# A change to a kernel

A Trainium2 kernel in Tile. Each change is traced through the code before it is run; then its result is given, and at the end why.

## The inputs

From the reference program:

~~~python
D_MODEL = 2048
BATCH = 1
SEQ = 256
DEPTH = 1
D_PLE = 256
D_MIX = D_MODEL
POOL_WIDTH = D_MIX // 2
POOL_GROUPS = 4
POOL_GC = POOL_WIDTH // POOL_GROUPS
POOL_WINDOWS = (2, 4, 8, 16)
ATTN_HEADS = 8
HEAD_DIM = 128
ATTN_WIDTH = ATTN_HEADS * HEAD_DIM
IDX_HEADS = 16
IDX_DIM = 64
TOPK_MAX = 256
N_BUCKETS = 32
MAX_DISTANCE = 128
D_FF = 5632
CONV_WIDTH = 3
Q_BLOCK = 128
EPS = 1e-6
IN_SIZES = (POOL_WIDTH, ATTN_WIDTH, ATTN_WIDTH, ATTN_WIDTH,
            IDX_HEADS * IDX_DIM, IDX_DIM, IDX_HEADS)
D_IN = sum(IN_SIZES)
kernel_name = "hymba_pool_dsa_convffn_ple"
_drawn_inputs = setup_inputs
def setup_inputs(seed: int = 0) -> dict:
    key = jax.random.key(seed)
    ks = jax.random.split(key, 20)
    f32 = jnp.float32
    nrm = lambda k, shape, scale: jax.random.normal(k, shape, f32) * scale
    return {
        "x": nrm(ks[0], (BATCH, SEQ, D_MODEL), 1.0),
        "p": nrm(ks[1], (DEPTH, BATCH, SEQ, D_PLE), 1.0),
        "g_mix": 1.0 + nrm(ks[2], (DEPTH, D_MODEL), 0.02),
        "w_in": nrm(ks[3], (DEPTH, D_MODEL, D_IN), D_MODEL ** -0.5),
        "w_pool": nrm(ks[4], (DEPTH, POOL_GROUPS, POOL_GC, POOL_GC), POOL_GC ** -0.5),
        "pool_scale": 1.0 + nrm(ks[5], (DEPTH, POOL_WIDTH), 0.02),
        "rel_bias": nrm(ks[6], (N_BUCKETS, ATTN_HEADS), 0.5),
        "w_out": nrm(ks[7], (DEPTH, D_MIX, D_MODEL), D_MIX ** -0.5),
        "g_ffn": 1.0 + nrm(ks[8], (DEPTH, D_MODEL), 0.02),
        "w_up": nrm(ks[9], (DEPTH, D_MODEL, 2 * D_FF), D_MODEL ** -0.5),
        "conv_w": 1.0 / CONV_WIDTH + nrm(ks[10], (DEPTH, CONV_WIDTH, 2 * D_FF), 0.2),
        "conv_b": nrm(ks[11], (DEPTH, 2 * D_FF), 0.01),
        "w_down": nrm(ks[12], (DEPTH, D_FF, D_MODEL), D_FF ** -0.5),
        "g_ple": 1.0 + nrm(ks[13], (DEPTH, D_MODEL), 0.02),
        "w_ple_gate": nrm(ks[14], (DEPTH, D_MODEL, D_MODEL), D_MODEL ** -0.5),
        "w_ple_proj": nrm(ks[15], (DEPTH, D_PLE, D_MODEL), D_PLE ** -0.5),
        "g_final": 1.0 + nrm(ks[16], (D_MODEL,), 0.02),
    }
def setup_inputs(seed=0):
    import zlib
    import numpy as np
    out = dict(_drawn_inputs(seed))
    spreads = {}
    factors = {'g_mix': 2.865,
     'pool_scale': 5.534,
     'g_ffn': 8.0,
     'conv_b': 22.703,
     'g_ple': 64.0,
     'g_final': 8.433}
    for name, (base, spread) in spreads.items():
        noise = np.random.default_rng([zlib.crc32(name.encode()), seed]).standard_normal(out[name].shape)
        drawn = base * np.exp(spread * noise) if base else spread * noise
        out[name] = __import__('jax').numpy.asarray(drawn.astype(out[name].dtype))
    for name, factor in factors.items():
        out[name] = (out[name] * factor).astype(out[name].dtype)
    return out
~~~

## The kernel

This version passes the check below.

~~~python
import math
from contextlib import ExitStack
import numpy as np
import concourse.bass as bass
import concourse.tile as tile
from concourse import mybir
from concourse._compat import with_exitstack
F32 = mybir.dt.float32
F32R = mybir.dt.float32r
AF = mybir.ActivationFunctionType
OP = mybir.AluOpType
AX = mybir.AxisListType
PSUM = bass.MemoryType.PSUM
DRAM = bass.MemoryType.DRAM
P = 128
S = 256
D = 2048
KT = D // P
NH = 8
IH = 16
FF = 5632
NF = FF // P
EPS = 1e-6
WINDOWS = (2, 4, 8, 16)
TOPK = 64
NEG = -3.0e38
BIG = 1.0e30
PAD = 16
C_GMIX, C_GFFN, C_GPLE, C_PS, C_CONV = 0, 16, 32, 48, 56
N_PRM = C_CONV + 2 * NF * 4
K_ACC0, K_ACC1, K_PEN0, K_PEN1, K_OH, K_INV = 0, 128, 384, 512, 768, 1152
N_CST = K_INV + 4 * PAD
@with_exitstack
def layer(ctx: ExitStack, tc: tile.TileContext, a: dict):
    nc = tc.nc
    V, A, T, G = nc.vector, nc.scalar, nc.tensor, nc.gpsimd
    cst = ctx.enter_context(tc.tile_pool(name="cst", bufs=1))
    wraw = ctx.enter_context(tc.tile_pool(name="wraw", bufs=4))
    whi = ctx.enter_context(tc.tile_pool(name="whi", bufs=3))
    wlo = ctx.enter_context(tc.tile_pool(name="wlo", bufs=3))
    tmp = ctx.enter_context(tc.tile_pool(name="tmp", bufs=2))
    dram = ctx.enter_context(tc.tile_pool(name="dram", bufs=1, space=DRAM))
    acc = ctx.enter_context(tc.tile_pool(name="acc", bufs=4, space=PSUM))
    aux = ctx.enter_context(tc.tile_pool(name="aux", bufs=4, space=PSUM))
    def unit(src, n=1024, keep=None):
        raw = wraw.tile([P, 1024], F32, name="raw")
        nc.sync.dma_start(raw[:, :n], src)
        hi = (keep or whi).tile([P, 1024], F32R, name="hi", bufs=8 if keep else None)
        A.copy(hi[:, :n], raw[:, :n])
        lo = (keep or wlo).tile([P, 1024], F32R, name="lo", bufs=8 if keep else None)
        V.tensor_sub(lo[:, :n], raw[:, :n], hi[:, :n].bitcast(F32))
        return hi, lo
    prm = cst.tile([P, N_PRM], F32, name="prm")
    nc.scalar.dma_start(prm, a["prm"])
    ident = cst.tile([P, P], F32, name="ident")
    nc.scalar.dma_start(ident, a["ident"])
    x = cst.tile([P, 2, D], F32, name="x")
    hT = cst.tile([P, KT, 2 * S], F32R, name="hT")
    rbc = cst.tile([P, S], F32, name="rbc")
    mhalf = cst.tile([P, 2], F32, name="mhalf")
    G.memset(mhalf, -0.5)
    NU = 4
    ub = cst.tile([P, NU, S + 2], F32, name="ub")
    G.memset(ub[:, :, 0:2], 0.0)
    def split(dst_hi, dst_lo, src, scale=None):
        if scale is None:
            A.copy(dst_hi, src)
            V.tensor_sub(dst_lo, src, dst_hi.bitcast(F32))
        else:
            A.activation(dst_hi, src, AF.Copy, scale=scale)
            V.scalar_tensor_tensor(dst_lo, src, scale, dst_hi.bitcast(F32),
                                   op0=OP.mult, op1=OP.subtract)
    def rstd_col(ssq, name):
        n = ssq.shape[1]
        ms = tmp.tile([P, n], F32, name="ms")
        V.tensor_scalar(ms, ssq, 1.0 / D, EPS, op0=OP.mult, op1=OP.add)
        return rstd_of(ms, name)
    def rstd_of(ms, name):
        n = ms.shape[1]
        r0 = tmp.tile([P, n], F32, name="r0")
        G.tensor_tensor(r0, ms, mhalf[:, :n], op=OP.pow)
        r1 = tmp.tile([P, n], F32, name="r1")
        V.tensor_mul(r1, r0, r0)
        V.scalar_tensor_tensor(r1, r1, -0.5, ms, op0=OP.mult, op1=OP.mult)
        r = cst.tile([P, n], F32, name=name)
        V.scalar_tensor_tensor(r, r1, 1.5, r0, op0=OP.add, op1=OP.mult)
        return r
    def rstd_rows(r):
        ps = aux.tile([P, 512], F32, name="ps")
        for t in range(2):
            T.matmul(ps[:, t * P:(t + 1) * P], r[:, t:t + 1].to_broadcast([P, P]), ident,
                     start=True, stop=True)
        V.tensor_copy(rbc, ps[:, :S])
    def cm_matmul(ps, hi, lo, act, kts, m, first, last, w0=0):
        for i, kt in enumerate(kts):
            w = slice(w0 + i * m, w0 + (i + 1) * m)
            T.matmul(ps[:m, :], hi[:, w], act[:, kt, :],
                     start=first and i == 0, stop=False)
            T.matmul(ps[:m, :S], lo[:, w], act[:, kt, :S],
                     start=False, stop=last and i == len(kts) - 1)
    def cm_tile(src, c, m=P):
        ps = acc.tile([P, 512], F32, name="pa")
        n = 8 * m
        for h in range(2):
            hi, lo = unit(src[c][:, h * n:(h + 1) * n], n)
            cm_matmul(ps, hi, lo, hT, range(8 * h, 8 * h + 8), m, h == 0, h == 1)
        return ps
    def cm_evict(dst, ps, p0=0, p1=P, rows=None):
        b = tmp.tile([P, S], F32, name="eb", bufs=3)
        A.copy(b[p0:p1], ps[p0:p1, S:])
        V.tensor_add(b[p0:p1], ps[p0:p1, :S], b[p0:p1])
        V.tensor_mul(dst, b[p0:p1], rbc[p0:p1])
    def tm_matmul(pss, hi, lo, act, kts, first, last, toks=(0, 1), n=512, w0=0):
        for i, kt in enumerate(kts):
            w = slice(w0 + i * n, w0 + (i + 1) * n)
            for t in toks:
                xh = act[:, kt, t * P:(t + 1) * P]
                xl = act[:, kt, S + t * P:S + (t + 1) * P]
                T.matmul(pss[t][:, :n], xh, hi[:, w], start=first and i == 0, stop=False)
                T.matmul(pss[t][:, :n], xh, lo[:, w], start=False, stop=False)
                T.matmul(pss[t][:, :n], xl, hi[:, w], start=False,
                         stop=last and i == len(kts) - 1)
    def to_hT(n, gcol):
        for kp in range(2):
            ps = aux.tile([P, 512], F32, name="ps")
            for j in range(2):
                kt = 4 * n + 2 * kp + j
                for t in range(2):
                    T.transpose(ps[:, j * S + t * P:j * S + (t + 1) * P],
                                x[:, t, kt * P:(kt + 1) * P], ident)
            for j in range(2):
                kt = 4 * n + 2 * kp + j
                split(hT[:, kt, :S], hT[:, kt, S:], ps[:, j * S:(j + 1) * S],
                      prm[:, gcol + kt:gcol + kt + 1])
    def add_residual(n, pss, ssq):
        for t in range(2):
            xs = x[:, t, n * 512:(n + 1) * 512]
            V.tensor_add(xs, pss[t], xs)
            sq = tmp.tile([P, 512], F32, name="sq")
            A.activation(sq, xs, AF.Square, accum_out=ssq[:, t, n:n + 1])
    def sum4(ssq):
        s = tmp.tile([P, 2], F32, name="s4")
        V.tensor_reduce(s, ssq, axis=AX.X, op=OP.add)
        return s
    ssq_f = cst.tile([P, 2, 4], F32, name="ssq_f")
    ssq_p = cst.tile([P, 2, 4], F32, name="ssq_p")
    with ExitStack() as c1:
        ar = c1.enter_context(tc.tile_pool(name="ar", bufs=1))
        catP = ar.tile([P, 8, 2 * S], F32R, name="catP")
        xr = [ar.tile([P, 8, S], F32, name="xr0", tag="tb"),
              ar.tile([P, 8, S], F32, name="xr1", tag="L1")]
        cc = ar.tile([P, N_CST], F32, name="cc")
        rb = ar.tile([32, NH], F32, name="rb")
        ssq0 = tmp.tile([P, 2, 4], F32, name="ssq0")
        ps_kw = aux.tile([P, 512], F32, name="ps")
        ps_qi = [acc.tile([P, 512], F32, name="pa") for _ in range(4)]
        for kt in range(KT):
            if kt < 2 or kt % 2 == 0:
                k1 = kt + 1 if kt < 2 else kt + 2
                nc.sync.dma_start(xr[kt // 8][:, kt % 8:(k1 - 1) % 8 + 1, :],
                                  a["xT"][:, kt:k1, :])
            hi, lo = unit(a["w_first"][kt], 592)
            split(hT[:, kt, :S], hT[:, kt, S:], xr[kt // 8][:, kt % 8, :],
                  prm[:, C_GMIX + kt:C_GMIX + kt + 1])
            cm_matmul(ps_kw, hi, lo, hT, (kt,), 80, kt == 0, kt == KT - 1, 512)
            for j in range(4):
                cm_matmul(ps_qi[j], hi, lo, hT, (kt,), P, kt == 0, kt == KT - 1, j * P)
            if kt in (6, 7):
                nc.sync.dma_start(x[:, kt - 6, :], a["x"][kt - 6])
            if kt >= 12:
                for t in range(2):
                    c = kt - 12
                    sq = tmp.tile([P, 512], F32, name="sq")
                    A.activation(sq, x[:, t, c * 512:(c + 1) * 512], AF.Square,
                                 accum_out=ssq0[:, t, c:c + 1])
        nc.scalar.dma_start(cc, a["cst"])
        nc.scalar.dma_start(rb, a["rel_bias"])
        r_mix = rstd_col(sum4(ssq0), "r_mix")
        rstd_rows(r_mix)
        kx = ar.tile([P, S], F32, name="kx")
        cm_evict(kx[0:64], ps_kw, 0, 64)
        nc.scalar.dma_start(kx[64:128], kx[0:64])
        wxT = ar.tile([P, S], F32, name="wxT")
        cm_evict(wxT[64:80], ps_kw, 64, 80)
        wx = ar.tile([P, 2, IH], F32, name="wx")
        def head_weights():
            psw = aux.tile([P, 512], F32, name="ps")
            for t in range(2):
                T.transpose(psw[:, t * IH:(t + 1) * IH], wxT[64:80, t * P:(t + 1) * P],
                            ident[64:80, 64:80])
            V.tensor_copy(wx, psw[:, :2 * IH])
        s0 = [cc[:, K_ACC0:K_ACC0 + P], cc[:, K_ACC1:K_ACC1 + S]]
        sc = [ar.tile([P, P], F32, name="sc0"), ar.tile([P, S], F32, name="sc1")]
        def query(ps):
            qx = ar.tile([P, S], F32, name="qx", bufs=5)
            cm_evict(qx, ps)
            return qx
        def score(j, qx):
            pds = [aux.tile([P, 512], F32, name="ps") for _ in range(2)]
            for e in range(2):
                q0 = slice(64 * e, 64 * e + 64)
                T.matmul(pds[e][:, :P], qx[q0, :P], kx[q0, :P], start=True, stop=True)
                T.matmul(pds[e][:, P:P + S], qx[q0, P:], kx[q0, :], start=True, stop=True)
            for e in range(2):
                h = 2 * j + e
                rl = ar.tile([P, 384], F32, name="rl", bufs=2)
                A.activation(rl, pds[e][:, :384], AF.Relu, scale=1.0 / 32.0)
                for t in range(2):
                    src = s0[t] if h == 0 else sc[t]
                    V.scalar_tensor_tensor(sc[t], rl[:, :P] if t == 0 else rl[:, P:],
                                           wx[:, t, h:h + 1], src, op0=OP.mult, op1=OP.add)
        qxs = [query(ps) for ps in ps_qi]
        qk = ar.tile([P, 2 * NH, S], F32, name="qk", tag="qkA")
        def qk_tile(j):
            cm_evict(qk[:, j, :], cm_tile(a["w_qk"], j))
        for j in range(4, IH // 2):
            ps = cm_tile(a["w_qi"], j - 4)
            qxs.append(query(ps))
            if j == 4:
                head_weights()
            score(j - 4, qxs[j - 4])
        for j in range(4):
            qk_tile(j)
            score(j + 4, qxs[j + 4])
        one = ar.tile([P, S], F32, name="one")
        G.memset(one, 1.0)
        m8, wk, cur = [], [], list(sc)
        for t in range(2):
            m8.append(ar.tile([P, 8], F32, name=f"m8{t}"))
            wk.append(ar.tile([P, P * (t + 1)], F32, name=f"wk{t}"))
        def topk_round(r, t):
            V.max(out=m8[t], in_=cur[t])
            if r < TOPK // 8 - 1:
                V.match_replace(out=wk[t], in_to_replace=m8[t], in_values=cur[t], imm_value=NEG)
                cur[t] = wk[t]
        def penalty(t):
            n = P * (t + 1)
            thr = m8[t][:, 7:8]
            gt = ar.tile([P, n], F32, name=f"gt{t}")
            cnt = ar.tile([P, 1], F32, name=f"cnt{t}")
            V.tensor_scalar(gt, sc[t], thr, None, op0=OP.is_gt, op1=OP.add, accum_out=cnt)
            need = ar.tile([P, 1], F32, name=f"need{t}")
            V.tensor_scalar(need, cnt, -1.0, float(TOPK), op0=OP.mult, op1=OP.add)
            eq = ar.tile([P, n], F32, name=f"eq{t}")
            V.tensor_scalar(eq, sc[t], thr, None, op0=OP.is_equal)
            V.tensor_tensor_scan(wk[t], one[:, :n], eq, 0.0, op0=OP.mult, op1=OP.add)
            V.scalar_tensor_tensor(eq, wk[t], need, eq, op0=OP.is_le, op1=OP.mult)
            V.tensor_add(gt, gt, eq)
            pn = ar.tile([P, n], F32, name=f"pen{t}")
            k0 = K_PEN0 if t == 0 else K_PEN1
            V.scalar_tensor_tensor(pn, gt, BIG, cc[:, k0:k0 + n], op0=OP.mult, op1=OP.add)
            return pn
        for r in range(TOPK // 8):
            qk_tile(4 + r)
            for t in range(2):
                topk_round(r, t)
        pen = []
        for t in range(2):
            qk_tile(12 + t)
            pen.append(penalty(t))
        for j in range(14, 16):
            qk_tile(j)
        psb = aux.tile([P, 512], F32, name="ps")
        T.matmul(psb[:NH, :384], rb, cc[:32, K_OH:K_OH + 384], start=True, stop=True)
        bv = ar.tile([NH, 384], F32, name="bv")
        V.tensor_copy(bv, psb[:NH, :384])
        bd = dram.tile([NH, P, 384], F32, name="bd")
        nc.scalar.dma_start(bd, bv[:, None, :].to_broadcast([NH, P, 384]))
        tb = ar.tile([P, NH, S], F32, name="tb", tag="tb")
        nc.scalar.dma_start(tb, bass.AP(tensor=bd.tensor, offset=bd.offset + 127,
                                        ap=[[383, P], [P * 384, NH], [1, S]]))
        L = [ar.tile([P, NH, P], F32, name="L0"), ar.tile([P, NH, S], F32, name="L1", tag="L1")]
        nm, sm = [], []
        for t in range(2):
            nm.append(ar.tile([P, NH], F32, name=f"nm{t}"))
            sm.append(ar.tile([P, NH], F32, name=f"sm{t}"))
        def logits(t):
            n = P * (t + 1)
            hb = 512 // n
            for h0 in range(0, NH, hb):
                pl = aux.tile([P, 512], F32, name="ps")
                for h in range(h0, h0 + hb):
                    T.matmul(pl[:, (h - h0) * n:(h - h0 + 1) * n],
                             qk[:, h, t * P:(t + 1) * P], qk[:, NH + h, :n],
                             start=True, stop=True)
                hs = slice(h0, h0 + hb)
                V.scalar_tensor_tensor(L[t][:, hs, :],
                                       pl.rearrange("p (h s) -> p h s", s=n), P ** -0.5,
                                       tb[:, hs, S - n:], op0=OP.mult, op1=OP.add)
        def softmax(t, hs):
            n = P * (t + 1)
            Lh = L[t][:, hs, :]
            V.tensor_add(Lh, Lh, pen[t][:, None, :].to_broadcast([P, hs.stop - hs.start, n]))
            V.tensor_reduce(nm[t][:, hs], Lh, axis=AX.X, op=OP.max, negate=True)
            for h in range(hs.start, hs.stop):
                A.activation(L[t][:, h, :], L[t][:, h, :], AF.Exp, bias=nm[t][:, h:h + 1],
                             accum_out=sm[t][:, h:h + 1])
            V.reciprocal(sm[t][:, hs], sm[t][:, hs])
            for h in range(hs.start, hs.stop):
                V.tensor_scalar(L[t][:, h, :], L[t][:, h, :], sm[t][:, h:h + 1], None,
                                op0=OP.mult)
        v = ar.tile([P, 2, NH * P], F32, name="v")
        for n in range(2):
            pss = [acc.tile([P, 512], F32, name="pa") for _ in range(2)]
            for g in range(8):
                hi, lo = unit(a["w_v"][n][:, g * 1024:(g + 1) * 1024])
                tm_matmul(pss, hi, lo, hT, (2 * g, 2 * g + 1), g == 0, g == 7)
                if n == 0 and g < 2:
                    logits(g)
                elif n == 0 and g >= 4:
                    softmax(0, slice(2 * (g - 4), 2 * (g - 4) + 2))
                elif n == 1 and g % 2 == 0:
                    softmax(1, slice(g, g + 2))
            for t in range(2):
                A.activation(v[:, t, n * 512:(n + 1) * 512], pss[t], AF.Copy,
                             scale=r_mix[:, t:t + 1])
        catA = ar.tile([P, NH, 2 * S], F32R, name="catA", tag="qkA")
        def transposed(h):
            pt = ar.tile([P, 2, 384], F32, name="pt", bufs=2)
            for e in range(2):
                pp = aux.tile([P, 512], F32, name="ps")
                T.transpose(pp[:, :P], L[0][:, h + e, :], ident)
                T.transpose(pp[:, P:S], L[1][:, h + e, :P], ident)
                T.transpose(pp[:, S:384], L[1][:, h + e, P:], ident)
                A.copy(pt[:, e, :], pp[:, :384])
            return pt
        def attend(h, pt):
            po = aux.tile([P, 512], F32, name="ps")
            for e in range(2):
                vs = slice((h + e) * P, (h + e + 1) * P)
                T.matmul(po[:, e * S:(e + 1) * S], v[:, 0, vs], pt[:, e, :S],
                         start=e == 0, stop=False, skip_group_check=True)
                T.matmul(po[:, e * S + P:(e + 1) * S], v[:, 1, vs], pt[:, e, S:],
                         start=False, stop=e == 1, skip_group_check=True)
            po2 = po.rearrange("p (e s) -> p e s", s=S)
            split(catA[:, h:h + 2, :S], catA[:, h:h + 2, S:], po2)
        pw = ar.tile([P, 4, 2, 2 * P], F32, name="pw", tag="tb")
        nc.scalar.dma_start(pw, a["w_pool"])
        def pooled(g, u):
            cur, w = u, 1
            while w < WINDOWS[g]:
                nx = ar.tile([P, 2, PAD + S], F32, name="pn", bufs=2)
                if 2 * w < WINDOWS[g]:
                    G.memset(nx[:, :, :PAD], 0.0)
                V.tensor_add(nx[:, :, PAD:], cur[:, :, PAD:], cur[:, :, PAD - w:PAD + S - w])
                cur, w = nx, 2 * w
            pl = ar.tile([P, 2, S], F32, name="pl", bufs=2)
            inv = cc[:, K_INV + g * PAD:K_INV + (g + 1) * PAD]
            V.tensor_mul(cur[:, :, PAD:2 * PAD], cur[:, :, PAD:2 * PAD],
                         inv[:, None, :].to_broadcast([P, 2, PAD]))
            V.scalar_tensor_tensor(pl, cur[:, :, PAD:], 1.0 / WINDOWS[g], u[:, :, PAD:],
                                   op0=OP.mult, op1=OP.subtract)
            return pl
        def pool_map(g, pl):
            po = aux.tile([P, 512], F32, name="ps")
            for d in range(2):
                for c in range(2):
                    T.matmul(po[:, d * S:(d + 1) * S], pw[:, g, c, d * P:(d + 1) * P],
                             pl[:, c, :], start=c == 0, stop=c == 1)
            for d in range(2):
                kt = 2 * g + d
                split(catP[:, kt, :S], catP[:, kt, S:], po[:, d * S:(d + 1) * S],
                      prm[:, C_PS + kt:C_PS + kt + 1])
        done = []
        for i, g in enumerate((3, 2, 1, 0)):
            u = ar.tile([P, 2, PAD + S], F32, name="pu", bufs=2)
            G.memset(u[:, :, :PAD], 0.0)
            for j in range(2):
                cm_evict(u[:, j, PAD:], cm_tile(a["w_u"], 2 * g + j))
                if j == 0:
                    pt = transposed(2 * i)
                else:
                    attend(2 * i, pt)
                    if done:
                        pool_map(*done.pop())
            done.append((g, pooled(g, u)))
        def out_units(n, pss, gs, first, last):
            for i, g in enumerate(gs):
                hi, lo = unit(a["w_out"][n][:, g * 1024:(g + 1) * 1024])
                act, k0 = (catP, 2 * g) if g < 4 else (catA, 2 * g - 8)
                tm_matmul(pss, hi, lo, act, (k0, k0 + 1), first and i == 0,
                          last and i == len(gs) - 1)
        def out_done(n, pss):
            add_residual(n, pss, ssq_f)
            to_hT(n, C_GFFN)
        for n in range(4):
            pss = [acc.tile([P, 512], F32, name="pa") for _ in range(2)]
            out_units(n, pss, (4, 5, 6), True, False)
            if n == 0:
                pool_map(*done.pop())
            out_units(n, pss, (7, 3, 2, 1, 0), False, True)
            out_done(n, pss)
    pin = ctx.enter_context(tc.tile_pool(name="pin", bufs=1))
    pr = pin.tile([P, 2, S], F32, name="pr")
    nc.scalar.dma_start(pr, a["pT"])
    pT = pin.tile([P, 2, 2 * S], F32R, name="pT")
    split(pT[:, :, :S], pT[:, :, S:], pr)
    with ExitStack() as c2:
        far = c2.enter_context(tc.tile_pool(name="far", bufs=1))
        aT = far.tile([P, NF, 2 * S], F32R, name="aT")
        r_ffn = rstd_col(sum4(ssq_f), "r_ffn")
        rstd_rows(r_ffn)
        nu = 0
        def conv(ps, c):
            nonlocal nu
            u = ub[:, nu % NU, :]
            nu += 1
            cm_evict(u[:, 2:], ps)
            k = C_CONV + 4 * c
            t = far.tile([P, S], F32, name="cv", bufs=4)
            A.activation(t, u[:, 2:], AF.Identity, bias=prm[:, k + 3:k + 4],
                         scale=prm[:, k + 2:k + 3])
            V.scalar_tensor_tensor(t, u[:, 1:S + 1], prm[:, k + 1:k + 2], t,
                                   op0=OP.mult, op1=OP.add)
            V.scalar_tensor_tensor(t, u[:, :S], prm[:, k:k + 1], t, op0=OP.mult, op1=OP.add)
            return t
        def up_pair(c, ps2):
            ts = [conv(ps2[e], 2 * c + e) for e in range(2)]
            A.activation(ts[0], ts[0], AF.Silu)
            V.tensor_mul(ts[0], ts[0], ts[1])
            split(aT[:, c, :S], aT[:, c, S:], ts[0])
        ps2 = [acc.tile([P, 512], F32, name="pa") for _ in range(2)]
        for h in range(2):
            for e in range(2):
                hi, lo = unit(a["w_up"][e][:, h * 1024:(h + 1) * 1024])
                cm_matmul(ps2[e], hi, lo, hT, range(8 * h, 8 * h + 8), P, h == 0, h == 1)
        up_pair(0, ps2)
        for c in range(1, NF):
            up_pair(c, [cm_tile(a["w_up"], 2 * c + e) for e in range(2)])
        for n in range(4):
            pss = [acc.tile([P, 512], F32, name="pa") for _ in range(2)]
            for g in range(NF // 2):
                hi, lo = unit(a["w_down"][n][:, g * 1024:(g + 1) * 1024])
                tm_matmul(pss, hi, lo, aT, (2 * g, 2 * g + 1), g == 0, g == NF // 2 - 1)
            add_residual(n, pss, ssq_p)
            to_hT(n, C_GPLE)
    with ExitStack() as c3:
        gar = c3.enter_context(tc.tile_pool(name="gar", bufs=1))
        pps = {}
        def project(n):
            pps[n] = [aux.tile([P, 512], F32, name="ps") for _ in range(2)]
            hi, lo = unit(a["w_pp"][n])
            tm_matmul(pps[n], hi, lo, pT, (0, 1), True, True)
        project(0)
        gf = gar.tile([P, D], F32, name="gf")
        nc.scalar.dma_start(gf, bass.AP(tensor=a["g_final"].tensor, offset=a["g_final"].offset,
                                        ap=[[0, P], [1, D]]))
        r_ple = rstd_col(sum4(ssq_p), "r_ple")
        gx = gar.tile([P, 2, D], F32, name="gx")
        ssq_o = gar.tile([P, 2, 5], F32, name="ssq_o")
        seen = gar.tile([P, 2], F32, name="seen")
        def finish(t, c0, n, pp, pg, slot):
            xs = x[:, t, c0:c0 + n]
            sg = gar.tile([P, 512], F32, name="sg", bufs=3)
            A.activation(sg[:, :n], pg, AF.Sigmoid, scale=r_ple[:, t:t + 1])
            V.tensor_mul(sg[:, :n], pp, sg[:, :n])
            V.tensor_add(xs, xs, sg[:, :n])
            sq = tmp.tile([P, 512], F32, name="sq")
            A.activation(sq[:, :n], xs, AF.Square, accum_out=ssq_o[:, t, slot:slot + 1])
            V.tensor_mul(gx[:, t, c0:c0 + n], xs, gf[:, c0:c0 + n])
        def store(t, slots):
            ms = gar.tile([P, 1], F32, name=f"ms{t}")
            V.tensor_scalar(ms, ssq_o[:, t, slots - 1:slots], seen[:, t:t + 1], 1.0 / D,
                            op0=OP.add, op1=OP.mult)
            r = rstd_of(ms, f"r_o{t}")
            for h in range(4):
                sl = gx[:, t, h * 512:(h + 1) * 512]
                if h % 2 == 0:
                    V.tensor_scalar(sl, sl, r, None, op0=OP.mult)
                else:
                    A.activation(sl, sl, AF.Copy, scale=r)
                eng = nc.sync if h % 2 == 0 else nc.scalar
                eng.dma_start(a["out"][t * P:(t + 1) * P, h * 512:(h + 1) * 512], sl)
        def sum_seen(t, slots):
            V.tensor_reduce(seen[:, t:t + 1], ssq_o[:, t, :slots - 1], axis=AX.X, op=OP.add)
            V.tensor_scalar(seen[:, t:t + 1], seen[:, t:t + 1], EPS * D, None, op0=OP.add)
        for n in range(3):
            pgs = [acc.tile([P, 512], F32, name="pa") for _ in range(2)]
            for g in range(8):
                hi, lo = unit(a["w_pg"][n][:, g * 1024:(g + 1) * 1024])
                tm_matmul(pgs, hi, lo, hT, (2 * g, 2 * g + 1), g == 0, g == 7)
                if g == 5:
                    project(n + 1)
            for t in range(2):
                finish(t, n * 512, 512, pps[n][t], pgs[t], n)
        sum_seen(0, 4)
        pgs = [acc.tile([P, 512], F32, name="pa") for _ in range(3)]
        ws = []
        for g in range(8):
            ws.append(unit(a["w_pg"][3][:, g * 1024:(g + 1) * 1024], keep=gar))
            tm_matmul(pgs, *ws[g], hT, (2 * g, 2 * g + 1), g == 0, g == 7, toks=(0,))
        finish(0, 1536, 512, pps[3][0], pgs[0], 3)
        store(0, 4)
        for c in range(2):
            for g in range(8):
                for i in range(2):
                    tm_matmul([None, pgs[1 + c][:, :S]], *ws[g], hT, (2 * g + i,), g + i == 0,
                              g + i == 8, toks=(1,), n=S, w0=i * 512 + c * S)
            finish(1, 1536 + c * S, S, pps[3][1][:, c * S:(c + 1) * S], pgs[1 + c][:, :S], 3 + c)
            if c == 0:
                sum_seen(1, 5)
        store(1, 5)
def _cm(w):
    k, c = w.shape
    return np.ascontiguousarray(
        w.reshape(k // P, P, c // P, P).transpose(2, 1, 0, 3).reshape(c // P, P, k))
def _tm(w, n=512):
    k, c = w.shape
    return np.ascontiguousarray(
        w.reshape(k // P, P, c // n, n).transpose(2, 1, 0, 3).reshape(c // n, P, k // P * n))
def _col(g):
    return np.asarray(g).reshape(-1, P).T
def _buckets():
    d = np.arange(S)
    big = 16 + np.floor(np.log(np.maximum(d, 1) / 16.0) / math.log(8.0) * 16 + 1e-9).astype(int)
    return np.where(d < 16, d, np.minimum(big, 31))
def _constants():
    c = np.zeros((P, N_CST), np.float32)
    p = np.arange(P)[:, None]
    s = np.arange(S)[None]
    c[:, K_ACC0:K_ACC0 + P] = np.where(s[:, :P] <= p, 0, NEG)
    c[:, K_ACC1:K_ACC1 + S] = np.where(s <= p + P, 0, NEG)
    c[:, K_PEN0:K_PEN0 + P] = np.where(s[:, :P] <= p, -BIG, -2 * BIG)
    c[:, K_PEN1:K_PEN1 + S] = np.where(s <= p + P, -BIG, -2 * BIG)
    b = _buckets()
    for i in range(384):
        c[b[max(255 - i, 0)], K_OH + i] = 1.0
    for g, w in enumerate(WINDOWS):
        c[:, K_INV + g * PAD:K_INV + (g + 1) * PAD] = (
            w / np.minimum(np.arange(PAD) + 1, w)).astype(np.float32)
    return c
def kernel(**inputs):
    import concourse.bacc as bacc
    from concourse.bass_utils import run_bass_kernel_spmd
    i = {k: np.asarray(v) for k, v in inputs.items()}
    w_in = i["w_in"][0]
    o = np.cumsum([0, 1024, 1024, 1024, 1024, 1024, 64, 16])
    order = np.arange(2 * NF).reshape(2, NF).T.reshape(-1)
    conv = np.concatenate([i["conv_w"][0], i["conv_b"]], 0)
    conv = conv.reshape(4, 2 * NF, P)[:, order].transpose(2, 1, 0).reshape(P, -1)
    arrays = {
        "prm": np.concatenate([_col(i["g_mix"]), _col(i["g_ffn"]), _col(i["g_ple"]),
                               _col(i["pool_scale"]), conv], 1),
        "ident": np.eye(P, dtype=np.float32),
        "cst": _constants(),
        "x": i["x"].reshape(2, P, D),
        "xT": i["x"][0].T.reshape(KT, P, S).transpose(1, 0, 2),
        "w_first": np.concatenate([w_in[:, o[4]:o[4] + 512], w_in[:, o[5]:o[7]]],
                                  1).reshape(KT, P, 592),
        "w_qi": _cm(w_in[:, o[4] + 512:o[5]]),
        "w_qk": _cm(w_in[:, o[1]:o[3]]),
        "w_v": _tm(w_in[:, o[3]:o[4]]),
        "w_u": _cm(w_in[:, :o[1]]),
        "w_pool": i["w_pool"][0].reshape(4, 2, P, 2 * P).transpose(2, 0, 1, 3),
        "rel_bias": i["rel_bias"],
        "w_out": _tm(i["w_out"][0]),
        "w_up": _cm(i["w_up"][0])[order],
        "w_down": _tm(i["w_down"][0]),
        "w_pg": _tm(i["w_ple_gate"][0]),
        "w_pp": _tm(i["w_ple_proj"][0]),
        "pT": i["p"][0, 0].T.reshape(2, P, S).transpose(1, 0, 2),
        "g_final": i["g_final"],
    }
    arrays = {k: np.ascontiguousarray(v) for k, v in arrays.items()}
    nc = bacc.Bacc("TRN2", target_bir_lowering=False, num_devices=1)
    aps = {k: nc.dram_tensor(f"in_{k}", v.shape, mybir.dt.from_np(v.dtype),
                             kind="ExternalInput").ap() for k, v in arrays.items()}
    aps["out"] = nc.dram_tensor("out", (S, D), F32, kind="ExternalOutput").ap()
    with tile.TileContext(nc) as tc:
        layer(tc, aps)
    r = run_bass_kernel_spmd(nc, [{f"in_{k}": v for k, v in arrays.items()}], core_ids=[0])
    return r.results[0]["out"].reshape(1, S, D)
~~~

## The check

Each version is built for the chip and then run in the instruction-level simulator with its race detector on. The run must end, and the outputs must be finite and agree with the reference within bounds. A version can fail by a data race, a semaphore race, a deadlock, NaN or inf, wrong values, a read of memory that it has not written, or a refusal by the build. The simulator fills memory that was never written with NaN and refuses most reads of bytes that still belong to an earlier tile. Tile gives a tile its slot at its first write; tiles of one tag take their slots in the order in which the code first writes them, while other ready work may be reordered; a deadlock over slots is found when the kernel is built. The race detector takes semaphore waits and drains, with what follows from them, as order. Queue order serves between TensorE's matmuls and transposes, except in the row-tile case below; on another engine it does not order a compute instruction's write after an earlier compute instruction's read, whatever the distance. It also counts as data races, when nothing orders them, two engines on one PSUM bank and 32-partition quadrant, reads included; two matmuls from different row tiles of one tiling mode into one bank and quadrant; and two Pool instructions in which different Q7 cores both read or both write the same 16 partitions, the cores being counted from each operand's start partition. A wait on an engine's compute instruction covers its earlier compute instructions. Most reads of SBUF or PSUM bytes last written under another tensor's name are refused, padding included.

## Change 1, to the kernel above

~~~diff
--- before.py
+++ after.py
@@ -26,8 +26,10 @@
 NEG = -3.0e38
 BIG = 1.0e30
 PAD = 16
+WARM = 4
+NVK = (NH * P + 80) // 3
+UNIT = 3 * NVK
 C_GMIX, C_GFFN, C_GPLE, C_PS, C_CONV = 0, 16, 32, 48, 56
-N_PRM = C_CONV + 2 * NF * 4
 K_ACC0, K_ACC1, K_PEN0, K_PEN1, K_OH, K_INV = 0, 128, 384, 512, 768, 1152
 N_CST = K_INV + 4 * PAD
 @with_exitstack
@@ -43,23 +45,27 @@
     acc = ctx.enter_context(tc.tile_pool(name="acc", bufs=4, space=PSUM))
     aux = ctx.enter_context(tc.tile_pool(name="aux", bufs=4, space=PSUM))
     def unit(src, n=1024, keep=None):
-        raw = wraw.tile([P, 1024], F32, name="raw")
+        raw = wraw.tile([P, UNIT], F32, name="raw")
         nc.sync.dma_start(raw[:, :n], src)
-        hi = (keep or whi).tile([P, 1024], F32R, name="hi", bufs=8 if keep else None)
+        hi = (keep or whi).tile([P, UNIT], F32R, name="hi", bufs=8 if keep else None)
         A.copy(hi[:, :n], raw[:, :n])
-        lo = (keep or wlo).tile([P, 1024], F32R, name="lo", bufs=8 if keep else None)
+        lo = (keep or wlo).tile([P, UNIT], F32R, name="lo", bufs=8 if keep else None)
         V.tensor_sub(lo[:, :n], raw[:, :n], hi[:, :n].bitcast(F32))
         return hi, lo
-    prm = cst.tile([P, N_PRM], F32, name="prm")
-    nc.scalar.dma_start(prm, a["prm"])
+    prm = cst.tile([P, C_CONV + S], F32, name="prm")
+    nc.sync.dma_start(prm, a["prm"])
     ident = cst.tile([P, P], F32, name="ident")
-    nc.scalar.dma_start(ident, a["ident"])
+    cnv = cst.tile([P, 2 * NF * 4], F32, name="cnv")
     x = cst.tile([P, 2, D], F32, name="x")
     hT = cst.tile([P, KT, 2 * S], F32R, name="hT")
     rbc = cst.tile([P, S], F32, name="rbc")
     mhalf = cst.tile([P, 2], F32, name="mhalf")
     G.memset(mhalf, -0.5)
     NU = 4
+    zero = rbc
+    G.memset(zero, 0.0)
+    act0 = tmp.tile([P, 2], F32, name="act0")
+    A.activation(act0, mhalf, AF.Relu)
     ub = cst.tile([P, NU, S + 2], F32, name="ub")
     G.memset(ub[:, :, 0:2], 0.0)
     def split(dst_hi, dst_lo, src, scale=None):
@@ -98,8 +104,9 @@
                      start=first and i == 0, stop=False)
             T.matmul(ps[:m, :S], lo[:, w], act[:, kt, :S],
                      start=False, stop=last and i == len(kts) - 1)
-    def cm_tile(src, c, m=P):
-        ps = acc.tile([P, 512], F32, name="pa")
+    def cm_tile(src, c, m=P, ps=None):
+        if ps is None:
+            ps = acc.tile([P, 512], F32, name="pa")
         n = 8 * m
         for h in range(2):
             hi, lo = unit(src[c][:, h * n:(h + 1) * n], n)
@@ -152,47 +159,68 @@
         cc = ar.tile([P, N_CST], F32, name="cc")
         rb = ar.tile([32, NH], F32, name="rb")
         ssq0 = tmp.tile([P, 2, 4], F32, name="ssq0")
-        ps_kw = aux.tile([P, 512], F32, name="ps")
-        ps_qi = [acc.tile([P, 512], F32, name="pa") for _ in range(4)]
+        def square_x(c):
+            for t in range(2):
+                sq = tmp.tile([P, 512], F32, name="sq")
+                A.activation(sq, x[:, t, c * 512:(c + 1) * 512], AF.Square,
+                             accum_out=ssq0[:, t, c:c + 1])
+        warm = aux.tile([P, 512], F32, name="ps")
+        pvk = [[(aux if n == 2 else acc).tile([P, 512], F32, name="ps" if n == 2 else "pa")
+                for _ in range(2)] for n in range(3)]
+        for _ in range(WARM):
+            T.matmul(warm[:, :S], zero[:, :P], zero, start=True, stop=True)
         for kt in range(KT):
-            if kt < 2 or kt % 2 == 0:
-                k1 = kt + 1 if kt < 2 else kt + 2
+            if kt == 1 or (kt and kt % 2 == 0):
+                k1 = kt + 1 if kt == 1 else kt + 2
                 nc.sync.dma_start(xr[kt // 8][:, kt % 8:(k1 - 1) % 8 + 1, :],
                                   a["xT"][:, kt:k1, :])
-            hi, lo = unit(a["w_first"][kt], 592)
-            split(hT[:, kt, :S], hT[:, kt, S:], xr[kt // 8][:, kt % 8, :],
+            hi, lo = unit(a["w_first"][kt], 3 * NVK)
+            split(hT[:, kt, :S], hT[:, kt, S:],
+                  xr[kt // 8][:, kt % 8, :] if kt else prm[:, C_CONV:],
                   prm[:, C_GMIX + kt:C_GMIX + kt + 1])
-            cm_matmul(ps_kw, hi, lo, hT, (kt,), 80, kt == 0, kt == KT - 1, 512)
-            for j in range(4):
-                cm_matmul(ps_qi[j], hi, lo, hT, (kt,), P, kt == 0, kt == KT - 1, j * P)
-            if kt in (6, 7):
-                nc.sync.dma_start(x[:, kt - 6, :], a["x"][kt - 6])
-            if kt >= 12:
-                for t in range(2):
-                    c = kt - 12
-                    sq = tmp.tile([P, 512], F32, name="sq")
-                    A.activation(sq, x[:, t, c * 512:(c + 1) * 512], AF.Square,
-                                 accum_out=ssq0[:, t, c:c + 1])
-        nc.scalar.dma_start(cc, a["cst"])
-        nc.scalar.dma_start(rb, a["rel_bias"])
+            for n in range(3):
+                tm_matmul(pvk[n], hi, lo, hT, (kt,), kt == 0, kt == KT - 1, n=NVK, w0=n * NVK)
+            if kt == 3:
+                nc.sync.dma_start(ident, a["ident"])
+            if kt in (7, 9, 11, 13):
+                c = (kt - 7) // 2
+                cs = slice(c * 512, (c + 1) * 512)
+                nc.sync.dma_start(x[:, :, cs], a["x"][:, :, cs])
+            if kt in (11, 13, 15):
+                square_x((kt - 11) // 2)
+        square_x(3)
+        nc.sync.dma_start(cc, a["cst"])
+        nc.sync.dma_start(rb, a["rel_bias"])
+        nc.sync.dma_start(cnv, a["conv"])
         r_mix = rstd_col(sum4(ssq0), "r_mix")
         rstd_rows(r_mix)
+        kd = ar.tile([P, 2, 2, 64], F32, name="kd")
+        wx = ar.tile([P, 2, IH], F32, name="wx")
+        v = ar.tile([P, 2, NH * P], F32, name="v")
+        for t in range(2):
+            rt = r_mix[:, t:t + 1]
+            for e in range(2):
+                A.activation(kd[:, t, e, :], pvk[2][t][:, NVK - 80:NVK - 16], AF.Copy, scale=rt)
+            A.activation(wx[:, t, :], pvk[2][t][:, NVK - 16:NVK], AF.Copy, scale=rt)
+        for n in range(3):
+            w = NVK if n < 2 else NVK - 80
+            for t in range(2):
+                vs = v[:, t, n * NVK:n * NVK + w]
+                if t == 0:
+                    A.activation(vs, pvk[n][t][:, :w], AF.Copy, scale=r_mix[:, t:t + 1])
+                else:
+                    V.tensor_scalar(vs, pvk[n][t][:, :w], r_mix[:, t:t + 1], None, op0=OP.mult)
         kx = ar.tile([P, S], F32, name="kx")
-        cm_evict(kx[0:64], ps_kw, 0, 64)
-        nc.scalar.dma_start(kx[64:128], kx[0:64])
-        wxT = ar.tile([P, S], F32, name="wxT")
-        cm_evict(wxT[64:80], ps_kw, 64, 80)
-        wx = ar.tile([P, 2, IH], F32, name="wx")
-        def head_weights():
-            psw = aux.tile([P, 512], F32, name="ps")
+        def index_keys():
+            ps = aux.tile([P, 512], F32, name="ps")
             for t in range(2):
-                T.transpose(psw[:, t * IH:(t + 1) * IH], wxT[64:80, t * P:(t + 1) * P],
-                            ident[64:80, 64:80])
-            V.tensor_copy(wx, psw[:, :2 * IH])
+                T.transpose(ps[:, t * P:(t + 1) * P], kd[:, t, :, :].rearrange("p e d -> p (e d)"),
+                            ident)
+            V.tensor_copy(kx, ps[:, :S])
         s0 = [cc[:, K_ACC0:K_ACC0 + P], cc[:, K_ACC1:K_ACC1 + S]]
         sc = [ar.tile([P, P], F32, name="sc0"), ar.tile([P, S], F32, name="sc1")]
         def query(ps):
-            qx = ar.tile([P, S], F32, name="qx", bufs=5)
+            qx = ar.tile([P, S], F32, name="qx", bufs=3)
             cm_evict(qx, ps)
             return qx
         def score(j, qx):
@@ -209,19 +237,30 @@
                     src = s0[t] if h == 0 else sc[t]
                     V.scalar_tensor_tensor(sc[t], rl[:, :P] if t == 0 else rl[:, P:],
                                            wx[:, t, h:h + 1], src, op0=OP.mult, op1=OP.add)
-        qxs = [query(ps) for ps in ps_qi]
         qk = ar.tile([P, 2 * NH, S], F32, name="qk", tag="qkA")
         def qk_tile(j):
             cm_evict(qk[:, j, :], cm_tile(a["w_qk"], j))
-        for j in range(4, IH // 2):
-            ps = cm_tile(a["w_qi"], j - 4)
+        qxs = []
+        for j in range(IH // 2):
+            ps = aux.tile([P, 512], F32, name="ps") if j == 0 else None
+            ps = cm_tile(a["w_qi"], j, ps=ps)
+            if j == 0:
+                index_keys()
             qxs.append(query(ps))
-            if j == 4:
-                head_weights()
-            score(j - 4, qxs[j - 4])
-        for j in range(4):
+            if j >= 2:
+                score(j - 2, qxs[j - 2])
+        for j in range(2):
             qk_tile(j)
-            score(j + 4, qxs[j + 4])
+            score(j + 6, qxs[j + 6])
+        psb = aux.tile([P, 512], F32, name="ps")
+        T.matmul(psb[:NH, :384], rb, cc[:32, K_OH:K_OH + 384], start=True, stop=True)
+        bv = ar.tile([NH, 384], F32, name="bv")
+        V.tensor_copy(bv, psb[:NH, :384])
+        bd = dram.tile([NH, P, 384], F32, name="bd")
+        nc.scalar.dma_start(bd, bv[:, None, :].to_broadcast([NH, P, 384]))
+        tb = ar.tile([P, NH, S], F32, name="tb", tag="tb")
+        nc.scalar.dma_start(tb, bass.AP(tensor=bd.tensor, offset=bd.offset + 127,
+                                        ap=[[383, P], [P * 384, NH], [1, S]]))
         one = ar.tile([P, S], F32, name="one")
         G.memset(one, 1.0)
         m8, wk, cur = [], [], list(sc)
@@ -250,43 +289,22 @@
             k0 = K_PEN0 if t == 0 else K_PEN1
             V.scalar_tensor_tensor(pn, gt, BIG, cc[:, k0:k0 + n], op0=OP.mult, op1=OP.add)
             return pn
-        for r in range(TOPK // 8):
-            qk_tile(4 + r)
-            for t in range(2):
-                topk_round(r, t)
-        pen = []
-        for t in range(2):
-            qk_tile(12 + t)
-            pen.append(penalty(t))
-        for j in range(14, 16):
-            qk_tile(j)
-        psb = aux.tile([P, 512], F32, name="ps")
-        T.matmul(psb[:NH, :384], rb, cc[:32, K_OH:K_OH + 384], start=True, stop=True)
-        bv = ar.tile([NH, 384], F32, name="bv")
-        V.tensor_copy(bv, psb[:NH, :384])
-        bd = dram.tile([NH, P, 384], F32, name="bd")
-        nc.scalar.dma_start(bd, bv[:, None, :].to_broadcast([NH, P, 384]))
-        tb = ar.tile([P, NH, S], F32, name="tb", tag="tb")
-        nc.scalar.dma_start(tb, bass.AP(tensor=bd.tensor, offset=bd.offset + 127,
-                                        ap=[[383, P], [P * 384, NH], [1, S]]))
         L = [ar.tile([P, NH, P], F32, name="L0"), ar.tile([P, NH, S], F32, name="L1", tag="L1")]
         nm, sm = [], []
         for t in range(2):
             nm.append(ar.tile([P, NH], F32, name=f"nm{t}"))
             sm.append(ar.tile([P, NH], F32, name=f"sm{t}"))
-        def logits(t):
+        def logits(t, h0):
             n = P * (t + 1)
             hb = 512 // n
-            for h0 in range(0, NH, hb):
-                pl = aux.tile([P, 512], F32, name="ps")
-                for h in range(h0, h0 + hb):
-                    T.matmul(pl[:, (h - h0) * n:(h - h0 + 1) * n],
-                             qk[:, h, t * P:(t + 1) * P], qk[:, NH + h, :n],
-                             start=True, stop=True)
-                hs = slice(h0, h0 + hb)
-                V.scalar_tensor_tensor(L[t][:, hs, :],
-                                       pl.rearrange("p (h s) -> p h s", s=n), P ** -0.5,
-                                       tb[:, hs, S - n:], op0=OP.mult, op1=OP.add)
+            pl = aux.tile([P, 512], F32, name="ps")
+            for h in range(h0, h0 + hb):
+                T.matmul(pl[:, (h - h0) * n:(h - h0 + 1) * n],
+                         qk[:, 2 * h, t * P:(t + 1) * P], qk[:, 2 * h + 1, :n],
+                         start=True, stop=True)
+            hs = slice(h0, h0 + hb)
+            V.scalar_tensor_tensor(L[t][:, hs, :], pl.rearrange("p (h s) -> p h s", s=n), P ** -0.5,
+                                   tb[:, hs, S - n:], op0=OP.mult, op1=OP.add)
         def softmax(t, hs):
             n = P * (t + 1)
             Lh = L[t][:, hs, :]
@@ -299,21 +317,20 @@
             for h in range(hs.start, hs.stop):
                 V.tensor_scalar(L[t][:, h, :], L[t][:, h, :], sm[t][:, h:h + 1], None,
                                 op0=OP.mult)
-        v = ar.tile([P, 2, NH * P], F32, name="v")
-        for n in range(2):
-            pss = [acc.tile([P, 512], F32, name="pa") for _ in range(2)]
-            for g in range(8):
-                hi, lo = unit(a["w_v"][n][:, g * 1024:(g + 1) * 1024])
-                tm_matmul(pss, hi, lo, hT, (2 * g, 2 * g + 1), g == 0, g == 7)
-                if n == 0 and g < 2:
-                    logits(g)
-                elif n == 0 and g >= 4:
-                    softmax(0, slice(2 * (g - 4), 2 * (g - 4) + 2))
-                elif n == 1 and g % 2 == 0:
-                    softmax(1, slice(g, g + 2))
+        for r in range(TOPK // 8):
+            qk_tile(2 + r)
             for t in range(2):
-                A.activation(v[:, t, n * 512:(n + 1) * 512], pss[t], AF.Copy,
-                             scale=r_mix[:, t:t + 1])
+                topk_round(r, t)
+        pen = []
+        for t in range(2):
+            qk_tile(10 + t)
+            pen.append(penalty(t))
+        for j in range(12, 16):
+            qk_tile(j)
+            if j >= 14:
+                h0 = 4 * (j - 14)
+                logits(0, h0)
+                softmax(0, slice(h0, h0 + 4))
         catA = ar.tile([P, NH, 2 * S], F32R, name="catA", tag="qkA")
         def transposed(h):
             pt = ar.tile([P, 2, 384], F32, name="pt", bufs=2)
@@ -361,19 +378,25 @@
                 kt = 2 * g + d
                 split(catP[:, kt, :S], catP[:, kt, S:], po[:, d * S:(d + 1) * S],
                       prm[:, C_PS + kt:C_PS + kt + 1])
-        done = []
+        done, pts = [], {}
         for i, g in enumerate((3, 2, 1, 0)):
             u = ar.tile([P, 2, PAD + S], F32, name="pu", bufs=2)
             G.memset(u[:, :, :PAD], 0.0)
             for j in range(2):
                 cm_evict(u[:, j, PAD:], cm_tile(a["w_u"], 2 * g + j))
-                if j == 0:
-                    pt = transposed(2 * i)
+                if i < 2:
+                    h0 = 4 * i + 2 * j
+                    logits(1, h0)
+                    softmax(1, slice(h0, h0 + 2))
                 else:
-                    attend(2 * i, pt)
-                    if done:
-                        pool_map(*done.pop())
+                    h0 = 4 * (i - 2) + 2 * j
+                    pts[h0] = transposed(h0)
+                    if h0:
+                        attend(h0 - 2, pts[h0 - 2])
+                if j == 1 and done:
+                    pool_map(*done.pop())
             done.append((g, pooled(g, u)))
+        attend(6, pts[6])
         def out_units(n, pss, gs, first, last):
             for i, g in enumerate(gs):
                 hi, lo = unit(a["w_out"][n][:, g * 1024:(g + 1) * 1024])
@@ -385,10 +408,10 @@
             to_hT(n, C_GFFN)
         for n in range(4):
             pss = [acc.tile([P, 512], F32, name="pa") for _ in range(2)]
-            out_units(n, pss, (4, 5, 6), True, False)
+            out_units(n, pss, (3, 2, 1), True, False)
             if n == 0:
                 pool_map(*done.pop())
-            out_units(n, pss, (7, 3, 2, 1, 0), False, True)
+            out_units(n, pss, (4, 5, 6, 7, 0), False, True)
             out_done(n, pss)
     pin = ctx.enter_context(tc.tile_pool(name="pin", bufs=1))
     pr = pin.tile([P, 2, S], F32, name="pr")
@@ -406,13 +429,13 @@
             u = ub[:, nu % NU, :]
             nu += 1
             cm_evict(u[:, 2:], ps)
-            k = C_CONV + 4 * c
+            k = 4 * c
             t = far.tile([P, S], F32, name="cv", bufs=4)
-            A.activation(t, u[:, 2:], AF.Identity, bias=prm[:, k + 3:k + 4],
-                         scale=prm[:, k + 2:k + 3])
-            V.scalar_tensor_tensor(t, u[:, 1:S + 1], prm[:, k + 1:k + 2], t,
+            A.activation(t, u[:, 2:], AF.Identity, bias=cnv[:, k + 3:k + 4],
+                         scale=cnv[:, k + 2:k + 3])
+            V.scalar_tensor_tensor(t, u[:, 1:S + 1], cnv[:, k + 1:k + 2], t,
                                    op0=OP.mult, op1=OP.add)
-            V.scalar_tensor_tensor(t, u[:, :S], prm[:, k:k + 1], t, op0=OP.mult, op1=OP.add)
+            V.scalar_tensor_tensor(t, u[:, :S], cnv[:, k:k + 1], t, op0=OP.mult, op1=OP.add)
             return t
         def up_pair(c, ps2):
             ts = [conv(ps2[e], 2 * c + e) for e in range(2)]
@@ -540,16 +563,16 @@
     conv = conv.reshape(4, 2 * NF, P)[:, order].transpose(2, 1, 0).reshape(P, -1)
     arrays = {
         "prm": np.concatenate([_col(i["g_mix"]), _col(i["g_ffn"]), _col(i["g_ple"]),
-                               _col(i["pool_scale"]), conv], 1),
+                               _col(i["pool_scale"]), i["x"][0].T[:P]], 1),
+        "conv": conv,
         "ident": np.eye(P, dtype=np.float32),
         "cst": _constants(),
-        "x": i["x"].reshape(2, P, D),
+        "x": i["x"].reshape(2, P, D).transpose(1, 0, 2),
         "xT": i["x"][0].T.reshape(KT, P, S).transpose(1, 0, 2),
-        "w_first": np.concatenate([w_in[:, o[4]:o[4] + 512], w_in[:, o[5]:o[7]]],
-                                  1).reshape(KT, P, 592),
-        "w_qi": _cm(w_in[:, o[4] + 512:o[5]]),
-        "w_qk": _cm(w_in[:, o[1]:o[3]]),
-        "w_v": _tm(w_in[:, o[3]:o[4]]),
+        "w_first": np.concatenate([w_in[:, o[3]:o[4]], w_in[:, o[5]:o[7]]],
+                                  1).reshape(KT, P, 3 * NVK),
+        "w_qi": _cm(w_in[:, o[4]:o[5]]),
+        "w_qk": _cm(w_in[:, o[1]:o[3]])[np.arange(2 * NH).reshape(2, NH).T.reshape(-1)],
         "w_u": _cm(w_in[:, :o[1]]),
         "w_pool": i["w_pool"][0].reshape(4, 2, P, 2 * P).transpose(2, 0, 1, 3),
         "rel_bias": i["rel_bias"],
~~~

### Trace

1. The diff, hunk by hunk.
 - Constants: `NVK = (NH * P + 80) // 3`, `UNIT = 3 * NVK`, `WARM = 4`; `N_PRM` goes.
 - `unit`: raw, hi and lo widen from 1024 to `UNIT` columns, the `keep` form in `gar` too.
 - Set-up: `prm` becomes `[P, C_CONV + S]`; new `cnv`; `ident` is loaded later; `zero = rbc`; new `act0`.
 - `cm_tile` takes an optional `ps`.
 - First phase: v, index keys and head weights go through `tm_matmul` into six `pvk` banks; `x` is loaded in column chunks; `kd` is new and `wxT` goes; `qx` drops from 5 to 3 buffers.
 - Query loop: all eight `w_qi` tiles; `kx` by transpose; `tb` is built earlier.
 - `logits` takes `h0`; `qk` order is interleaved; `softmax(0)` moves beside the qk tiles.
 - `w_u` loop: `logits(1)`, `softmax(1)`, then transposes and `attend`.
 - `out_units` order changes; conv reads `cnv`; the host arrays follow.

2. Shapes. NVK = 1104 // 3 = 368 and UNIT = 1104, so `reshape(KT, P, 3 * NVK)` matches 1024 + 80 columns. For n = 2, w0 = 736 and the slice ends at 1104. Its last 80 columns are 288:352 for keys and 352:368 for weights, as `NVK - 80:NVK - 16` and `NVK - 16:NVK` say. v takes 368 + 368 + 288 = 1024. A 368-column fp32 output is 1472 bytes, inside one bank.

3. Loads. Is every x chunk there before use? At kt = 0 `prm[:, C_CONV:]` holds the first 128 rows of xT. At kt = 1 the slice is 1:2; at kt = 2 it is 2:4; at kt = 14, 6:8 of `xr[1]`. `xr[0][:, 0]` is neither written nor read. Columns of `x` arrive at 7, 9, 11, 13; squares for c = 0, 1, 2 run at 11, 13, 15 and c = 3 after the loop. `ident` is loaded at kt = 3, ahead of `rstd_rows`. The loads close.

4. PSUM. acc holds `pvk[0]` and `pvk[1]`, four banks; aux holds `warm` and `pvk[2]`, three, and `rstd_rows` takes the fourth. `warm` has no reader and frees after its matmuls. The j = 0 query bank is first written before the `index_keys` bank, in code order; both need only earlier evictions. Accumulation is one group per bank: `start` at kt = 0, `stop` at kt = 15. No second group is opened there while it runs. Closed.

5. `zero = rbc`: `G.memset(zero, 0.0)` writes it, the warm matmuls read it, `V.tensor_copy(rbc, ps[:, :S])` overwrites it later. The tile is one object, so Tile's dependency tracking covers the write after read. `act0` reads `mhalf`, which is memset first. GpSimd memsets touch SBUF only. Closed.

6. Keys and queries. `kd` holds the 64 key columns twice, both scaled by the token's `r_mix`; its transpose puts key d on partitions d and 64 + d, as `score` needs. The PSUM-to-SBUF copies run on ScalarE or VectorE, which can read PSUM. For `qx`, query 2 is written before score 0; query 3 needs the slot of query 0, which score 0 frees without needing query 3. Three slots suffice.

7. Head order. The permutation is 0, 8, 1, 9, ..., so slot 2h is q of head h and 2h + 1 its k; `logits` reads those. At j = 14 it reads slots 0 to 7, at j = 15 slots 8 to 15. `pen[0]` was made after tile 10. Values agree.

8. Does the `tb` tag close a cycle? `nc.scalar.dma_start(pw, a["w_pool"])` stands before the loop where `logits(1, h0)` still reads `tb`, with one slot. pw waits for those reads. They need qk, tb and an aux bank, not pw. The first reader of pw is `pool_map` at i = 1, j = 1, after `logits(1, 6)`. Ready work may pass the waiting DMA, so there is no cycle. `catA` in tag `qkA` is first written by `attend(0, ...)` at i = 2, j = 1, also after the last qk read.

9. Transposed tiles. `pts[4]` reuses the slot of `pts[0]`, whose reader `attend(0, ...)` comes before it in the code. `out_units` starts with groups 3, 2, 1, already mapped; group 0 is mapped before its use at the end. Closed.

10. Space. Growth touches the largest pools, so the total is formed, per partition. The Trainium skill on SBUF gives 224 KiB active less 16 KiB descriptor scratch, about 208 KiB, or 212992 bytes.
 - cst: prm 1248, ident 512, cnv 1408, x 16384, hT 32768, rbc 1024, ub 4128, eight small tiles at 32 each 256: 57728.
 - wraw, whi, wlo: ten tiles of 4416: 44160.
 - tmp: eb 3072, sq 4096, six small tags 384: 7552.
 - Always live: 109440.

11. The `ar` scope: catP 16384, tb 8192, L1 8192, cc 4864, rb 32, kd 1024, wx 128, v 8192, kx 1024, sc 1536, qx 3072, rl 3072, qkA 16384, one 1024, m8 64, wk 1536, gt 1536, cnt and need 128, eq 1536, pen 1536, bv 1536, L0 4096, nm and sm 128, pt 6144, pn 4352, pl 4096, pu 4352. The sum is 104160. With 109440 it is 213600, which is 608 over 212992. The old version by the same count is 105152 + 106208 = 211360, inside.

12. The `gar` scope is worse. `keep=gar` makes eight hi and eight lo tiles of 4416: 70656. gf 8192, gx 16384, sg 6144 and small tiles 160 bring it to 101536. pin adds pr 2048 and pT 4096. Total 109440 + 6144 + 101536 = 217120, over by 4128. Before, it was 105152 + 6144 + 96416 = 207712. The kept units use only 1024 of 1104 columns, so 5120 bytes are pure padding. Could the slots be narrower? The tile shape is `[P, UNIT]` in both arms, and slots are sized to the tile.

13. The `far` scope: aT 90112, cv 4096, with 109440 and 6144, is 209792, inside.

14. Weighing. The dataflow, tags, PSUM banks and values close. The remaining fault is space: two scopes exceed 212992 bytes, by 608 and by 4128, and this depends on no schedule. It is met at the build, before any run. The doubt is that the 208 KiB figure is stated as approximate and the true allocator limit is not printed. The forecast is that the build refuses the kernel for lack of SBUF.

Verdict before the run: the build refuses it (chance of passing: 32 in 100).

### Result

The version was refused by the build.

~~~text
ValueError: Not enough space for pool "ar" with 101.71875 kb per partition, max_allocated=0 in MemoryType.SB. There was 100.96875 kb per partition left
  Pool allocated at kernel.py:155
  line 593, in kernel: layer(tc, aps)
~~~

## Trying a fix

Steps 11 and 12 found this. The message's 101.71875 kb for `ar` is step 11's 104160 bytes; its 100.96875 kb left is 103392, a gap of 768. Sharing `kd`'s slot with the later `one` gives 1024; kept units at 1024 columns free step 12's 5120 in `gar`.

~~~diff
--- before.py
+++ after.py
@@ -48,7 +48,7 @@
         raw = wraw.tile([P, UNIT], F32, name="raw")
         nc.sync.dma_start(raw[:, :n], src)
-        hi = (keep or whi).tile([P, UNIT], F32R, name="hi", bufs=8 if keep else None)
+        hi = (keep or whi).tile([P, 1024 if keep else UNIT], F32R, name="hi", bufs=8 if keep else None)
         A.copy(hi[:, :n], raw[:, :n])
-        lo = (keep or wlo).tile([P, UNIT], F32R, name="lo", bufs=8 if keep else None)
+        lo = (keep or wlo).tile([P, 1024 if keep else UNIT], F32R, name="lo", bufs=8 if keep else None)
         V.tensor_sub(lo[:, :n], raw[:, :n], hi[:, :n].bitcast(F32))
         return hi, lo
@@ -195,5 +195,5 @@
         r_mix = rstd_col(sum4(ssq0), "r_mix")
         rstd_rows(r_mix)
-        kd = ar.tile([P, 2, 2, 64], F32, name="kd")
+        kd = ar.tile([P, 2, 2, 64], F32, name="kd", tag="kd")
         wx = ar.tile([P, 2, IH], F32, name="wx")
         v = ar.tile([P, 2, NH * P], F32, name="v")
@@ -262,5 +262,5 @@
         nc.scalar.dma_start(tb, bass.AP(tensor=bd.tensor, offset=bd.offset + 127,
                                         ap=[[383, P], [P * 384, NH], [1, S]]))
-        one = ar.tile([P, S], F32, name="one")
+        one = ar.tile([P, S], F32, name="one", tag="kd")
         G.memset(one, 1.0)
         m8, wk, cur = [], [], list(sc)
~~~

`ar` falls to 103136 bytes against 103392 left. After `pin`, `gar` has 97248 and needs 96416; `far` needs 94208. The memset of `one` waits for the two transposes that read `kd`, and these never need `one`, so no cycle arises. The hidden risk is the `pw` load, written in the code ahead of the last `tb` reads in the same one-slot tag. It can wait while ready work passes, so a pass is more likely. Chance of passing: 72 in 100.

The patched version passed the check.

The run confirms that every pool now fits and that dataflow, tags and values pass, the early `pw` load included; nothing was run on a chip. The patch cures the fault for the check and leaves about 256 bytes spare in `ar`. It gives up only that the memset of `one` may precede the transposes of `kd`. The `keep` hunk was not tested alone, so its need rests on the count.

## Why change 1 failed

A pool must fit in the bytes left per partition once the pools open beside it are placed; the build's message states this. The older kernel fitted because its ten streaming slots were 320 bytes narrower each and its set-up smaller. The change's growth lay outside `ar`, which itself shrank by 2048 bytes, less than the 4288 added around it.

On a chip. The build refuses this version, so no program exists and nothing reaches a chip.

The trace in hindsight. The forecast was right, and step 11 decided it: its `ar` sum was exact.

Step 11's shortage, "608 over 212992", is too small: the subtraction is right, but the build was short by 768 bytes. The 160 bytes between are not explained by the printed code. Step 12's "over by 4128" has the same error, and step 14 repeats both in "by 608 and by 4128"; with the space the build reported, `gar` at 101536 is 4288 over. No run showed that second shortage; the patched version, with `gar` at 96416, does not have it.

The doubt in step 14 is settled as far as the verdict goes: the space left for `ar` was printed, though not the allocator's limit itself. The closed doubts on PSUM, tags and values could not be tested in the refused version; the patched version, in which those lines stand apart from the slot that `kd` and `one` share, passed.

To carry over. When a change widens or adds tiles, multiply the growth of each by every slot that uses it, including a kept variant in another pool, and add up each scope that is open together to the byte against the space left.
